# PEER routing: sub-key score matmuls merged into block-diagonal form, PSUM score banks re-laid, and next-head scores issued early on TensorE

A Trainium2 kernel in raw Bass, reviewed for correctness before it was run.

## The reference

~~~python
import jax, jax.numpy as jnp
from jax import lax
import numpy as np
D_MODEL = 1024
BATCH = 1
SEQ = 1024
DEPTH = 1
HEAD_DIM = 64
SWA_Q_HEADS = 8
SWA_KV_HEADS = 2
SWA_GROUP = SWA_Q_HEADS // SWA_KV_HEADS
WINDOW = 128
BLOCK = 128
FOX_HEADS = 8
SWA_WIDTH = SWA_Q_HEADS * HEAD_DIM
SWA_KV_WIDTH = SWA_KV_HEADS * HEAD_DIM
FOX_WIDTH = FOX_HEADS * HEAD_DIM
NUM_BUCKETS = 32
MAX_DISTANCE = 128
PEER_HEADS = 8
N_KEYS = 128
N_EXPERTS = N_KEYS * N_KEYS
PEER_TOPK = 16
PEER_QDIM = 128
PEER_HALF = PEER_QDIM // 2
PEER_CHUNK = 128
N_MOD = 6
EPS = 1e-6
NEG = -1e30
IN_SPLITS = (SWA_WIDTH, SWA_KV_WIDTH, SWA_KV_WIDTH, FOX_WIDTH, FOX_WIDTH, FOX_WIDTH, FOX_HEADS, D_MODEL, D_MODEL)
IN_WIDTH = sum(IN_SPLITS)
IN_OFFSETS = tuple(int(o) for o in np.cumsum(IN_SPLITS)[:-1])
kernel_name = "gated_swa_fox_peer_hybrid"
def _rmsnorm(x, g):
    xf = x.astype(jnp.float32)
    xf = xf * lax.rsqrt(jnp.mean(xf * xf, axis=-1, keepdims=True) + EPS)
    return xf.astype(x.dtype) * g
def _modulate(h, shift, scale):
    return h * (1 + scale[:, None, :]) + shift[:, None, :]
def _t5_bucket(dist):
    dist = np.clip(dist, 0, None)
    max_exact = NUM_BUCKETS // 2
    large = max_exact + (np.log(np.maximum(dist, 1) / max_exact) / np.log(MAX_DISTANCE / max_exact)
                         * (NUM_BUCKETS - max_exact)).astype(np.int32)
    large = np.minimum(large, NUM_BUCKETS - 1)
    return np.where(dist < max_exact, dist, large).astype(np.int32)
def _swa_attention(q, k, v, sinks, rel_bias):
    B, S = q.shape[0], q.shape[1]
    nb = S // BLOCK
    q = q.reshape(B, nb, BLOCK, SWA_KV_HEADS, SWA_GROUP, HEAD_DIM)
    k = k.reshape(B, S, SWA_KV_HEADS, HEAD_DIM)
    v = v.reshape(B, S, SWA_KV_HEADS, HEAD_DIM)
    def band(t):
        tp = jnp.pad(t, ((0, 0), (BLOCK, 0), (0, 0), (0, 0)))
        prev = tp[:, :S].reshape(B, nb, BLOCK, SWA_KV_HEADS, HEAD_DIM)
        return jnp.concatenate([prev, t.reshape(B, nb, BLOCK, SWA_KV_HEADS, HEAD_DIM)], axis=2)
    kb, vb = band(k), band(v)
    logits = jnp.einsum('bnqhgd,bnkhd->bnhgqk', q, kb).astype(jnp.float32) * (HEAD_DIM ** -0.5)
    qi = np.arange(BLOCK)[:, None]
    kj = np.arange(2 * BLOCK)[None, :]
    dist = qi + BLOCK - kj
    in_band = (dist >= 0) & (dist < WINDOW)
    key_exists = (np.arange(nb)[:, None, None] * BLOCK + kj[None] - BLOCK) >= 0
    valid = in_band[None] & key_exists
    bias = rel_bias[_t5_bucket(dist)].astype(jnp.float32)
    bias = jnp.transpose(bias, (2, 0, 1)).reshape(SWA_KV_HEADS, SWA_GROUP, BLOCK, 2 * BLOCK)
    logits = logits + bias[None, None]
    logits = jnp.where(valid[None, :, None, None], logits, NEG)
    sink = jnp.broadcast_to(sinks.astype(jnp.float32).reshape(SWA_KV_HEADS, SWA_GROUP, 1, 1),
                            logits.shape[:-1] + (1,))
    p = jax.nn.softmax(jnp.concatenate([logits, sink], axis=-1), axis=-1)[..., :-1]
    o = jnp.einsum('bnhgqk,bnkhd->bnqhgd', p.astype(v.dtype), vb)
    return o.reshape(B, S, SWA_WIDTH)
def _fox_attention(q, k, v, log_f):
    B, S = q.shape[0], q.shape[1]
    nb = S // BLOCK
    q = q.reshape(B, S, FOX_HEADS, HEAD_DIM)
    k = k.reshape(B, S, FOX_HEADS, HEAD_DIM)
    v = v.reshape(B, S, FOX_HEADS, HEAD_DIM)
    F = jnp.transpose(jnp.cumsum(log_f, axis=1), (0, 2, 1))
    qb = jnp.transpose(q.reshape(B, nb, BLOCK, FOX_HEADS, HEAD_DIM), (1, 0, 2, 3, 4))
    Fb = jnp.transpose(F.reshape(B, FOX_HEADS, nb, BLOCK), (2, 0, 1, 3))
    kpos = jnp.arange(S)
    def block(args):
        qi, Fi, n = args
        s = jnp.einsum('bqhd,bkhd->bhqk', qi, k).astype(jnp.float32) * (HEAD_DIM ** -0.5)
        s = s + Fi[..., :, None] - F[:, :, None, :]
        qpos = n * BLOCK + jnp.arange(BLOCK)
        s = jnp.where((kpos[None, :] <= qpos[:, None])[None, None], s, NEG)
        p = jax.nn.softmax(s, axis=-1)
        return jnp.einsum('bhqk,bkhd->bqhd', p.astype(v.dtype), v)
    out = lax.map(block, (qb, Fb, jnp.arange(nb)))
    return jnp.transpose(out, (1, 0, 2, 3, 4)).reshape(B, S, FOX_WIDTH)
def _peer(h, w_query, sub_keys, expert_down, expert_up):
    B, S, D = h.shape
    ht = h.reshape(-1, PEER_CHUNK, D)
    def chunk(xc):
        T = xc.shape[0]
        q = (xc @ w_query).reshape(T, PEER_HEADS, 2, PEER_HALF)
        s = jnp.einsum('thpd,hpkd->thpk', q, sub_keys).astype(jnp.float32)
        s1, i1 = lax.top_k(s[:, :, 0], PEER_TOPK)
        s2, i2 = lax.top_k(s[:, :, 1], PEER_TOPK)
        cand = (s1[..., :, None] + s2[..., None, :]).reshape(T, PEER_HEADS, PEER_TOPK * PEER_TOPK)
        cidx = (i1[..., :, None] * N_KEYS + i2[..., None, :]).reshape(T, PEER_HEADS, PEER_TOPK * PEER_TOPK)
        top, pos = lax.top_k(cand, PEER_TOPK)
        idx = jnp.take_along_axis(cidx, pos, axis=-1)
        g = jax.nn.softmax(top, axis=-1).astype(xc.dtype)
        u = expert_down[idx]
        act = jax.nn.gelu(jnp.einsum('td,thkd->thk', xc, u), approximate=False)
        vv = expert_up[idx]
        return jnp.einsum('thk,thkd->td', g * act, vv)
    return lax.map(chunk, ht).reshape(B, S, D)
def setup_inputs(seed: int = 0) -> dict:
    key = jax.random.key(seed)
    ks = jax.random.split(key, 20)
    f32 = jnp.float32
    nrm = lambda k, shape, s: jax.random.normal(k, shape, f32) * s
    return {
        "x": nrm(ks[0], (BATCH, SEQ, D_MODEL), 1.0),
        "c": nrm(ks[1], (BATCH, D_MODEL), 1.0),
        "norm_mix_g": 1.0 + nrm(ks[2], (DEPTH, D_MODEL), 0.02),
        "norm_ffn_g": 1.0 + nrm(ks[3], (DEPTH, D_MODEL), 0.02),
        "w_ada": nrm(ks[4], (DEPTH, D_MODEL, N_MOD * D_MODEL), 0.5 * D_MODEL ** -0.5),
        "b_ada": nrm(ks[5], (DEPTH, N_MOD * D_MODEL), 0.02),
        "w_in": nrm(ks[6], (DEPTH, D_MODEL, IN_WIDTH), D_MODEL ** -0.5),
        "b_forget": 2.0 + nrm(ks[7], (DEPTH, FOX_HEADS), 0.5),
        "sinks": nrm(ks[8], (DEPTH, SWA_Q_HEADS), 0.5),
        "w_branch_a": nrm(ks[9], (DEPTH, SWA_WIDTH, D_MODEL), SWA_WIDTH ** -0.5),
        "w_branch_b": nrm(ks[10], (DEPTH, FOX_WIDTH, D_MODEL), FOX_WIDTH ** -0.5),
        "w_out": nrm(ks[11], (DEPTH, D_MODEL, D_MODEL), D_MODEL ** -0.5),
        "rel_bias": nrm(ks[12], (NUM_BUCKETS, SWA_Q_HEADS), 0.5),
        "w_query": nrm(ks[13], (DEPTH, D_MODEL, PEER_HEADS * PEER_QDIM), D_MODEL ** -0.5),
        "sub_keys": nrm(ks[14], (DEPTH, PEER_HEADS, 2, N_KEYS, PEER_HALF), PEER_HALF ** -0.5),
        "expert_down": nrm(ks[15], (DEPTH, N_EXPERTS, D_MODEL), D_MODEL ** -0.5),
        "expert_up": nrm(ks[16], (DEPTH, N_EXPERTS, D_MODEL), 0.3),
        "final_norm_g": 1.0 + nrm(ks[17], (D_MODEL,), 0.02),
    }
def reference(x, c, norm_mix_g, norm_ffn_g, w_ada, b_ada, w_in, b_forget, sinks, w_branch_a,
              w_branch_b, w_out, rel_bias, w_query, sub_keys, expert_down, expert_up, final_norm_g):
    c_act = jax.nn.silu(c)
    for l in range(DEPTH):
        mod = c_act @ w_ada[l] + b_ada[l]
        sh1, sc1, gt1, sh2, sc2, gt2 = jnp.split(mod, N_MOD, axis=-1)
        h = _modulate(_rmsnorm(x, norm_mix_g[l]), sh1, sc1)
        proj = h @ w_in[l]
        qa, ka, va, qb, kb, vb, fl, gla, glb = jnp.split(proj, IN_OFFSETS, axis=-1)
        log_f = jax.nn.log_sigmoid((fl + b_forget[l]).astype(jnp.float32))
        oa = _swa_attention(qa, ka, va, sinks[l], rel_bias)
        ob = _fox_attention(qb, kb, vb, log_f)
        mixed = jax.nn.sigmoid(gla) * (oa @ w_branch_a[l]) + jax.nn.sigmoid(glb) * (ob @ w_branch_b[l])
        x = x + gt1[:, None, :] * (mixed @ w_out[l])
        h2 = _modulate(_rmsnorm(x, norm_ffn_g[l]), sh2, sc2)
        x = x + gt2[:, None, :] * _peer(h2, w_query[l], sub_keys[l], expert_down[l], expert_up[l])
    return _rmsnorm(x, final_norm_g)
_drawn_inputs = setup_inputs
def setup_inputs(seed=0):
    import zlib
    import numpy as np
    out = dict(_drawn_inputs(seed))
    spreads = {}
    factors = {'norm_mix_g': 8.0,
     'norm_ffn_g': 7.541,
     'b_ada': 4.055,
     'b_forget': 2.716,
     'sinks': 104.297,
     'rel_bias': 3.675,
     'final_norm_g': 22.616}
    for name, (base, spread) in spreads.items():
        noise = np.random.default_rng([zlib.crc32(name.encode()), seed]).standard_normal(out[name].shape)
        drawn = base * np.exp(spread * noise) if base else spread * noise
        out[name] = __import__('jax').numpy.asarray(drawn.astype(out[name].dtype))
    for name, factor in factors.items():
        out[name] = (out[name] * factor).astype(out[name].dtype)
    return out
~~~

## The kernel before

This version passed the check below.

Parts that the change does not touch are left out, as marked.

~~~python
from contextlib import ExitStack
import numpy as np
import concourse.bass as bass
from concourse import mybir
F32 = mybir.dt.float32
F32R = mybir.dt.float32r
U32 = mybir.dt.uint32
BF16 = mybir.dt.bfloat16
ALU = mybir.AluOpType
ACT = mybir.ActivationFunctionType
AX = mybir.AxisListType
P = 128
D = 1024
KT = D // P
S = 1024
TT = S // P
HALF = 512
NH = S // HALF
QW = 256
DT = 6
SD = DT * P
GTILES = TT - DT
HD = 64
QKV_CHUNKS = 18
FL_COL = 2304
GATE_COL = 2312
FOX_HEADS = 8
PAIRS = 4
WINDOW = 128
BUCKETS = 32
LINE = 384
PEER_HEADS = 8
TOPK = 16
N_KEYS = 128
TABLE_TOKENS = 64
REGIONS = ((0, 1, 16, 0), (1, 3, 8, 16), (4, 4, 4, 40), (8, 8, 1, 56))
CANDS = 64
N_CHUNKS = N_KEYS
EPS = 1e-6
NEG = -1e30
TAKEN = -3e38
SCALE = HD ** -0.5
SBUF_BASE = 16512
# ... lines 44 to 59 left out
class Memory:
    def __init__(self, nc, ctx):
        self.nc, self.ctx = nc, ctx
        self.psum = ctx.enter_context(nc.psum_tensor("psum", [P, 8, HALF], F32))
# ... lines 64 to 66 left out
    def sem(self, name):
        return self.nc.alloc_semaphore(name)
# ... lines 69 to 71 left out
    def dram(self, name, shape):
        return self.nc.dram_tensor(name, shape, F32, kind="Internal").ap()
# ... lines 74 to 91 left out
def constants(nc, m, t):
    zeroed = m.sem("const_zeroed")
    made = m.sem("const_made")
    with nc.Block() as block:
        @block.gpsimd
        def _(pool):
# ... lines 98 to 105 left out
            nc.gpsimd.iota(t.iota[:], pattern=[[1, P]], base=0, channel_multiplier=0,
                           allow_small_or_imprecise_dtypes=True).then_inc(made, 1)
            pool.wait_ge(made, 3)
class NormEnd:
    UNITS = NH * KT
    FULL = 4
    GRP = TT // NH
    def __init__(self, nc, m, t, name, which, rows, scaled, banks, kb):
        self.nc, self.m, self.t, self.which = nc, m, t, which
        self.rows, self.scaled, self.banks = rows, scaled, banks
# ... lines 116 to 159 left out
def first_norm(nc, m, t, a):
    SLOTS = 4
    BANKS = 6
# ... lines 163 to 187 left out
    GRP = end.GRP
    with nc.Block() as block:
        @block.sync
        def _(sp):
# ... lines 192 to 199 left out
            for src, n in ((a.c, 1), (a.b_ada, 6), (a.norm_mix_g, 1), (a.norm_ffn_g, 1)):
                sp.dma_start(rows[at:at + n * KT, :], src[0].rearrange("(k p) -> k p", p=P)).then_inc(small, 16)
                at += n * KT
            for k in range(2):
# ... lines 204 to 216 left out
        def _(act):
            act.wait_ge(cturned, 1)
            nc.scalar.activation(t.cols[:], m.psum[:, 6, 0:9 * KT], ACT.Copy).then_inc(columns, 1)
            act.wait_ge(columns, 1)
            nc.scalar.activation(sig[:], t.ccol[:], ACT.Sigmoid).then_inc(act_sig, 1)
# ... lines 222 to 273 left out
        def _(pe):
            pe.wait_ge(small, 64)
            nc.tensor.transpose(m.psum[:, 6, 0:9 * KT], rows[:], t.ident[0:9 * KT, 0:9 * KT]).then_inc(cturned, 1)
            for u in range(BANKS):
                end.turn(pe, u)
# ... lines 279 to 292 left out
def projections(nc, m, t, a):
# ... lines 294 to 313 left out
    MODS = 4
    NQ, NG = QKV_CHUNKS, 2 * KT
    FL = NQ + NG
    PART = 512
    with nc.Block() as block:
# ... lines 319 to 338 left out
        def _(act):
            def split(g, u, n=P):
                act.wait_ge(landed[u], (g - u) * 8 + 16)
                if not (isinstance(g, int) and g < 2):
                    act.wait_ge(done, g - 1)
                nc.scalar.activation(w_hi[:, u, :, 0:n], raw[:, u, :, 0:n], ACT.Copy).then_inc(hi, 1)
            def q_step(g, u):
                split(g + 1, 1 - u)
                act.wait_ge(done, g + 1)
                nc.scalar.activation(t.qkvT[:, g], m.psum[:, 2 * u:2 * u + 2], ACT.Copy).then_inc(out, 1)
            def g_step(g, u, last=False):
                if not last:
# ... lines 351 to 543 left out
def attention(nc, m, t):
    JOBS = [(br, par, n if br or not par else TT - 1 - n) for br in (0, 1) for par in (0, 1) for n in range(TT)]
    NJ = len(JOBS)
    NS = sum(1 for j in JOBS if j[0] == 1)
    FOX = NJ - NS
    AHEAD_S = 3
# ... lines 550 to 587 left out
    NGR = before[NJ]
    assert NGR % 2 == 0 and NJ % len(scs) == 0
    NC = NGR // 2
# ... lines 591 to 594 left out
    def copies(eng, copy, mine, sem, i, j):
        for x, grp in enumerate(groups[j]):
            G = before[j] + x
# ... lines 598 to 614 left out
    with nc.Block() as block:
# ... lines 616 to 630 left out
        def _(pool):
            for par in range(2):
                nc.gpsimd.memset(q_st[(1 - par) * HD:(2 - par) * HD, :, par], 0.0).then_inc(q_zero, 1)
            pool.wait_ge(q_zero, 2)
            nc.gpsimd.tensor_copy(k_st[:, 0], t.qkvT[:, 10]).then_inc(k_fox, 1)
            def pair(i, last):
                after(pool, scored, i * NJ)
                hold(pool, t)
# ... lines 639 to 649 left out
        def _(pe):
            for sem in (scored, turned, weighted):
                pe.sem_inc(sem, 1)
            def score(i, j):
                br, par, n = JOBS[j]
                if isinstance(i, int) and i == 0 and j == 0:
# ... lines 656 to 675 left out
            def turn(i, j):
                pe.wait_ge(expd, i * NJ + (j + 1))
                k0 = keys(JOBS[j])[0]
                for x, grp in enumerate(groups[j]):
                    G = before[j] + x
# ... lines 681 to 686 left out
            def weigh(i, j):
                br, par, n = JOBS[j]
                G = before[j + 1]
# ... lines 690 to 697 left out
                mm.then_inc(weighted, 1)
            def pair(i, last):
                for j in range(NJ):
                    run(i, last, j, (score, AHEAD_S), (turn, 1), (weigh, 0))
# ... lines 702 to 706 left out
        def _(act):
# ... lines 708 to 717 left out
            def copy(i, j):
                copies(act, lambda o, x: nc.scalar.activation(o, x, ACT.Copy), 0, copied_a, i, j)
            def stage(br, c, sem):
                for par in range(2):
                    rows = slice(par * HD, (par + 1) * HD)
                    if not isinstance(c, int):
                        hold(act, t)
                    nc.scalar.activation(q_st[rows, br, par], t.qkvT[rows, c], ACT.Copy, scale=SCALE) \
                        .then_inc(sem, 1)
            def pair(i, last):
                for j in range(NJ):
                    run(i, last, j, (exp, AHEAD_S), (copy, 1))
# ... lines 730 to 738 left out
            copy(0, 0)
            pairs(act, pair)
        @block.vector
        def _(dve):
# ... lines 743 to 782 left out
            def divide(i, j):
                br, par, n = JOBS[j]
                dve.wait_ge(inv, i * NJ + (j + 1))
                after(dve, weighted, i * NJ + (j + 1))
                nc.vector.tensor_scalar(t.o[:, 1 - br, n, bass.ds(i * P + par * HD, HD)],
                                        m.psum[:, 6 + j % 2, 0:HD], rc[:, j:j + 1], None, ALU.mult) \
                    .then_inc(normed, 1)
            def pair(i, last):
                for j in range(NJ):
                    run(i, last, j, (maximum, AHEAD_S), (denominator, 0), (negate, AHEAD_S), (invert, 0),
# ... lines 793 to 796 left out
            copy(0, 0)
            pairs(dve, pair)
def mixing(nc, m, t, a):
    KB = 4
# ... lines 801 to 820 left out
    UNITS = 2 * KB * NH
    with nc.Block() as block:
# ... lines 823 to 840 left out
        def _(pe):
# ... lines 842 to 850 left out
            def chunk(g, u):
# ... lines 852 to 854 left out
                for br in range(2):
                    for h in range(NH):
                        cols = slice(h * HALF, (h + 1) * HALF)
                        mm = three_pass(nc, m.psum[:, 4 * u + 2 * br + h],
                                        lambda k: w_hi[:, u, br * KB + k], lambda k: w_lo[:, u, br * KB + k],
# ... lines 860 to 864 left out
        def _(act):
            for x in range(UNITS):
                c, h = divmod(x, NH)
                act.wait_ge(turned, x + 1)
                nc.scalar.activation(oT_hi[:, c, h * HALF:(h + 1) * HALF], m.psum[:, x % 8], ACT.Copy) \
                    .then_inc(o_hi, 1)
            def split(g, u):
                act.wait_ge(landed[u], (g - u) * 16 + 32)
                if not (isinstance(g, int) and g < 2):
                    act.wait_ge(done, g - 1)
                nc.scalar.activation(w_hi[:, u], raw[:, u], ACT.Copy).then_inc(hi, 1)
            def step(g, u, last=False):
                if not last:
                    split(g + 1, 1 - u)
                act.wait_ge(summed, g + 1)
                hold(act, t)
                nc.scalar.activation(t.mixT_hi[:, g], mix[:, u], ACT.Copy).then_inc(m_hi, 1)
            split(0, 0)
            step(0, 0)
# ... lines 884 to 887 left out
            step(KT - 2, 0)
            step(KT - 1, 1, last=True)
        @block.vector
        def _(dve):
            for x in range(UNITS):
                c, h = divmod(x, NH)
                cols = slice(h * HALF, (h + 1) * HALF)
                dve.wait_ge(o_hi, x + 1)
                nc.vector.tensor_tensor(oT_lo[:, c, cols], m.psum[:, x % 8], oT_hi[:, c, cols].bitcast(F32),
# ... lines 897 to 912 left out
        def _(pool):
# ... lines 914 to 926 left out
            step(KT - 2, 0)
            step(KT - 1, 1, last=True)
def out_and_norm(nc, m, t, a):
    SLOTS = 4
    GRP = TT // NH
# ... lines 932 to 955 left out
    with nc.Block() as block:
        @block.sync
        def _(sp):
            for k in range(KT):
# ... lines 960 to 962 left out
                if k >= KT - NH:
                    h = k - (KT - NH)
                    rows = slice(h * GRP * P, (h + 1) * GRP * P)
                    sp.dma_start(x[:, h * GRP:(h + 1) * GRP], a.x[0, rows, :].rearrange("(i p) n -> p i n", p=P)) \
                        .then_inc(x_landed[h], 16)
            for i in range(TT):
                sp.wait_ge(added, 2 * i + 2)
                sp.dma_start(t.x1[i * P:(i + 1) * P, :], x[:, i]).then_inc(stored[i], 16)
            for i in range(TT):
                sp.wait_ge(stored[i], 16)
        @block.scalar
        def _(act):
            for k in range(KT):
                act.wait_ge(w_landed[k % SLOTS], 16 * (k // SLOTS + 1))
                nc.scalar.activation(w_hi[:, k], raw[:, k % SLOTS], ACT.Copy).then_inc(hi, 1)
            for i in range(TT):
                act.wait_ge(added, 2 * i + 2)
# ... lines 980 to 997 left out
        def _(pe):
            def product(b, i, h, k):
                rows = slice(i * P, (i + 1) * P)
                cols = slice(h * HALF, (h + 1) * HALF)
                out = m.psum[:, b]
                nc.tensor.matmul(out, t.mixT_hi[:, k, rows], w_hi[:, k, cols], start=k == 0, stop=False)
                nc.tensor.matmul(out, t.mixT_hi[:, k, rows], w_lo[:, k, cols], start=False, stop=False)
                return nc.tensor.matmul(out, t.mixT_lo[:, k, rows], w_hi[:, k, cols], start=False,
                                        stop=k == KT - 1)
            for k in range(KT):
# ... lines 1008 to 1021 left out
        def _(dve):
            def scale(g):
                c = slice(GRP * g, GRP * g + GRP)
                dve.wait_ge(squared, GRP * (g + 1))
                nc.vector.tensor_scalar(mean[:, c], ssq[:, c], 1.0 / D, EPS, ALU.mult, ALU.add) \
# ... lines 1027 to 1034 left out
            for g in range(NH * TT):
                i, h = divmod(g, NH)
                cols = slice(h * HALF, (h + 1) * HALF)
                dve.wait_ge(done, g + 1)
                if g >= 2:
# ... lines 1040 to 1061 left out
class Ahead:
# ... lines 1063 to 1085 left out
    def split(self, act, n, u):
        act.wait_ge(self.landed[u], (n - u) * 8 + 16)
        at_least(act, self.gelued, n * 2 - 2)
        self.nc.scalar.activation(self.hi[:, u], self.raw[:, u], ACT.Copy).then_inc(self.hi_done, 1)
    def rest(self, pool, n, u):
        pool.wait_ge(self.hi_done, n + 1)
# ... lines 1092 to 1104 left out
        self.nc.scalar.activation(self.out[:, u, cols], psum[:, 0:cols.stop - cols.start], ACT.Gelu) \
            .then_inc(self.gelued, 1)
    def finish(self, sp):
        for u in range(2):
            sp.wait_ge(self.stored[u], 16 * (self.count // 2))
AHEAD_HEADS = 2 * PEER_HEADS
AHEAD_ROUTING = AHEAD_HEADS + 4
AHEAD_TABLE = 48
AHEAD = AHEAD_ROUTING + AHEAD_TABLE
FRESH = N_CHUNKS - AHEAD
def routing(nc, m, t, a):
    HT = TT // 2
    ah = Ahead(nc, m, t, a, "ra_", 0, AHEAD_ROUTING)
    raw = m.at("r_raw", [P, 2, KT, P], 84)
    w_hi = m.at("r_hi", [P, 2, KT, P], 92, F32R)
    w_lo = m.at("r_lo", [P, 2, KT, P], 100, F32R)
    qT = m.at("r_qT", [P, 2, S], 108)
    knat = m.at("r_keys", [P, 2 * PEER_HEADS, HD], 116)
    kT = m.at("r_keysT", [P, PEER_HEADS, P], 120)
    left = m.at("r_left", [P, 4, P], 124)
    best = m.at("r_best", [P, 2, TT, 2, TOPK], 126)
    where = m.at("r_where", [P, 2, TT, 2, TOPK], 128, U32)
    cand = m.at("r_cand", [P, 2, HT, CANDS], 130)
    cleft = m.at("r_cand_left", [P, HT, CANDS], 132)
    low = m.at("r_low_bits", [P, 2, P], 133, U32)
    dec = m.at("r_decoded", [P, 5, P], 158)
    fpos = m.at("r_flat_place", [P, P], 160.5, U32)
    top = m.at("r_top", [P, 2, TT, TOPK], 134)
    pos = m.at("r_pos", [P, 2, TT, TOPK], 135, U32)
    ab = m.at("r_ab", [P, 2, P], 136, U32)
    abf = m.at("r_ab_float", [P, 2, P], 137)
    wf = m.at("r_where_float", [P, TT, 2, TOPK], 138)
    less = m.at("r_less", [P, TT, TOPK], 139)
    ex = m.at("r_exp", [P, TT, TOPK], 139.5)
    rsum = m.at("r_sum", [P, TT], 140)
    rinv = m.at("r_inv", [P, TT], 140.25)
    kst = m.at("r_keys_staged", [P, 2, P], 141)
    hot = m.at("r_hot", [P, 2, TT * TOPK, TOPK], 142)
    landed = [m.sem(f"r_w_landed{i}") for i in range(2)]
    keysl = m.sem("r_keys_landed")
    kturned = m.sem("r_keys_turned")
    kcopied = m.sem("r_keys_copied")
    kstaged = m.sem("r_keys_staged_done")
    hi = m.sem("r_hi_done")
    lo = m.sem("r_lo_done")
    produced = m.sem("r_produced")
    drained = m.sem("r_drained")
    scored = m.sem("r_scored")
    v1 = m.sem("r_first_values")
    x1 = m.sem("r_first_places")
    l1 = m.sem("r_left_made")
    v2 = m.sem("r_second_values")
    x2 = m.sem("r_second_places")
    cd = m.sem("r_cands")
    cv1 = m.sem("r_cand_first")
    cx1 = m.sem("r_cand_first_places")
    cl1 = m.sem("r_cand_left_made")
    cv2 = m.sem("r_cand_second")
    cx2 = m.sem("r_cand_second_places")
    bits = m.sem("r_low_bits_done")
    decd = m.sem("r_decoded_done")
    ints = m.sem("r_ints")
    floats = m.sem("r_floats")
    lessd = m.sem("r_lessed")
    expd = m.sem("r_expd")
    sums = m.sem("r_sums")
    invd = m.sem("r_invd")
    hotd = m.sem("r_hotd")
    vald = m.sem("r_vald")
    outd = m.sem("r_outd")
    H = PEER_HEADS
    N = TT * TOPK
    PAIRS_T = TT // 2
    UNITS = 6
    END_UNIT = H * UNITS
    def score_at(i, s):
        return m.psum[:, 4 + 2 * ((i // 2) % 2) + s, (i % 2) * P:(i % 2 + 1) * P]
    def last(g):
        return isinstance(g, int) and g == H - 1
    with nc.Block() as block:
        @block.sync
        def _(sp):
            sp.dma_start(knat[:], a.sub_keys[0].rearrange("h s k d -> k (h s) d")).then_inc(keysl, 16)
            w_q = a.w_query[0].rearrange("(k p) (c n) -> c p k n", p=P, n=P)
            def load_w(g, u):
                at_least(sp, lo, g - 1)
                sp.dma_start(raw[:, u], w_q[g]).then_inc(landed[u], 16)
            def head(g, u):
                if not (isinstance(g, int) and g >= H - 2):
                    load_w(g + 2, u)
                ah.load(sp, g * 2 + 2, 0)
                ah.store(sp, g * 2, 0)
                ah.load(sp, g * 2 + 3, 1)
                ah.store(sp, g * 2 + 1, 1)
            load_w(0, 0)
            load_w(1, 1)
            ah.load(sp, 0, 0)
            ah.load(sp, 1, 1)
            steps(sp, 0, H, 2, head)
            for n in range(AHEAD_HEADS, AHEAD_ROUTING):
                if n + 2 < AHEAD_ROUTING:
                    ah.load(sp, n + 2, n % 2)
                ah.store(sp, n, n % 2)
            ah.finish(sp)
        @block.tensor
        def _(pe):
            pe.wait_ge(keysl, 16)
            for q in range(2):
                for i in range(4):
                    h = 4 * q + i
                    mm = nc.tensor.transpose(m.psum[:, 2 + q, i * P:(i + 1) * P],
                                             knat[:, 2 * h:2 * h + 2].rearrange("p s d -> p (s d)"), t.ident[:])
                mm.then_inc(kturned, 1)
            pe.wait_ge(kcopied, 2)
            def query(g, u, unit):
                pe.wait_ge(lo, g + 1)
                for h in range(NH):
                    at_least(pe, drained, unit + (h - 1))
                    three_pass(nc, quarters(m.psum[:, h]), lambda k: w_hi[:, u, k], lambda k: w_lo[:, u, k],
                               lambda k: cols_of(t.hT_hi, k, h), lambda k: cols_of(t.hT_lo, k, h), KT) \
                        .then_inc(produced, 1)
            def ahead_half(n, u, h, unit):
                if h == 0:
                    pe.wait_ge(ah.lo_done, n + 1)
                pe.wait_ge(drained, unit - 1)
                for k in range(KT):
                    mm = ah.product(m.psum[:, h], u, h, k)
                mm.then_inc(produced, 1)
            def score(g, u, pair):
                if pair == 0:
                    pe.wait_ge(kstaged, g + 1)
                    pe.wait_ge(drained, g * UNITS + 2)
                if not (isinstance(g, int) and g == 0 and pair < 2):
                    pe.wait_ge(x1, g * 2 * TT + (4 * pair - 4))
                    pe.wait_ge(l1, g * 2 * TT + (4 * pair - 4))
                for i in (2 * pair, 2 * pair + 1):
                    for s in range(2):
                        rows = slice(s * HD, (s + 1) * HD)
                        mm = nc.tensor.matmul(score_at(i, s), qT[rows, u, i * P:(i + 1) * P], kst[rows, u],
                                              start=True, stop=True)
                mm.then_inc(scored, 1)
            def head(g, u):
                unit = g * UNITS + 2
                score(g, u, 0)
                score(g, u, 1)
                ahead_half(g * 2, 0, 0, unit)
                score(g, u, 2)
                ahead_half(g * 2, 0, 1, unit + 1)
                score(g, u, 3)
                ahead_half(g * 2 + 1, 1, 0, unit + 2)
                ahead_half(g * 2 + 1, 1, 1, unit + 3)
                if not last(g):
                    query(g + 1, 1 - u, unit + 4)
            query(0, 0, 0)
            steps(pe, 0, H, 2, head)
            for n in range(AHEAD_HEADS, AHEAD_ROUTING):
                for h in range(NH):
                    ahead_half(n, n % 2, h, END_UNIT + NH * (n - AHEAD_HEADS) + h)
        @block.scalar
        def _(act):
            for q in range(2):
                act.wait_ge(kturned, q + 1)
                nc.scalar.activation(kT[:, 4 * q:4 * q + 4], m.psum[:, 2 + q].rearrange("p (h k) -> p h k", k=P),
                                     ACT.Copy).then_inc(kcopied, 1)
            def split(g, u, unit):
                act.wait_ge(landed[u], (g - u) * 8 + 16)
                at_least(act, produced, unit)
                nc.scalar.activation(w_hi[:, u], raw[:, u], ACT.Copy).then_inc(hi, 1)
            def queries(g, u, unit):
                if not (isinstance(g, int) and g < 2):
                    act.wait_ge(scored, g * PAIRS_T - PAIRS_T)
                hold(act, t)
                nc.scalar.activation(kst[:, u], kT[:, g], ACT.Copy).then_inc(kstaged, 1)
                for h in range(NH):
                    act.wait_ge(produced, unit + (h + 1))
                    nc.scalar.activation(qT[:, u, h * HALF:(h + 1) * HALF], m.psum[:, h], ACT.Copy) \
                        .then_inc(drained, 1)
            def gelu(n, u, h, unit):
                act.wait_ge(produced, unit + 1)
                ah.gelu(act, m.psum[:, h], n, u, h)
                act.wait_ge(ah.gelued, n * 2 + (h + 1))
                act.sem_inc(drained, 1)
            def softmax_exp(g):
                act.wait_ge(lessd, g + 1)
                nc.scalar.activation(ex[:], less[:], ACT.Exp).then_inc(expd, 1)
            def head(g, u):
                unit = g * UNITS + 2
                if not (isinstance(g, int) and g >= H - 2):
                    split(g + 2, u, unit)
                ah.split(act, g * 2 + 1, 1)
                gelu(g * 2, 0, 0, unit)
                gelu(g * 2, 0, 1, unit + 1)
                ah.split(act, g * 2 + 2, 0)
                gelu(g * 2 + 1, 1, 0, unit + 2)
                if not (isinstance(g, int) and g == 0):
                    softmax_exp(g - 1)
                gelu(g * 2 + 1, 1, 1, unit + 3)
                if not last(g):
                    queries(g + 1, 1 - u, unit + 4)
            act.wait_ge(kcopied, 2)
            split(0, 0, 0)
            split(1, 1, 0)
            queries(0, 0, 0)
            ah.split(act, 0, 0)
            steps(act, 0, H, 2, head)
            for n in range(AHEAD_HEADS, AHEAD_ROUTING):
                if n + 1 < AHEAD_ROUTING:
                    ah.split(act, n + 1, (n + 1) % 2)
                for h in range(NH):
                    gelu(n, n % 2, h, END_UNIT + NH * (n - AHEAD_HEADS) + h)
                    if n == AHEAD_ROUTING - 2 and h == 0:
                        softmax_exp(H - 1)
        @block.vector
        def _(dve):
            def held(g):
                if not isinstance(g, int):
                    hold(dve, t)
            def first_level(g, u, pair):
                jobs = [(i, s) for i in (2 * pair, 2 * pair + 1) for s in range(2)]
                def n(i, s):
                    return g * 2 * TT + (2 * i + s + 1)
                lf = {(i, s): left[:, 2 * (i % 2) + s] for i, s in jobs}
                if not (isinstance(g, int) and g < 2) and pair == 0:
                    dve.wait_ge(outd, g * 3 - 3)
                for i, s in jobs:
                    if s == 0 and i % 2 == 0:
                        dve.wait_ge(scored, g * PAIRS_T + (pair + 1))
                        held(g)
                    nc.vector.max(best[:, u, i, s, 0:8], score_at(i, s)).then_inc(v1, 1)
                for i, s in jobs:
                    dve.wait_ge(v1, n(i, s))
                    held(g)
                    nc.vector.max_index(where[:, u, i, s, 0:8], best[:, u, i, s, 0:8], score_at(i, s)) \
                        .then_inc(x1, 1)
                for i, s in jobs:
                    if not (isinstance(g, int) and g == 0 and pair == 0):
                        dve.wait_ge(x2, n(i, s) - 4)
                        held(g)
                    nc.vector.match_replace(lf[i, s], best[:, u, i, s, 0:8], score_at(i, s), TAKEN).then_inc(l1, 1)
                for i, s in jobs:
                    dve.wait_ge(l1, n(i, s))
                    held(g)
                    nc.vector.max(best[:, u, i, s, 8:16], lf[i, s]).then_inc(v2, 1)
# ... lines 1348 to 1351 left out
            def second_level(g, u, hf):
# ... lines 1353 to 1359 left out
                held(g)
                mine = slice(HT * hf, HT * hf + HT)
                for first, rows, w, at in REGIONS:
                    s1 = best[:, u, mine, 0, first:first + rows].unsqueeze(3).to_broadcast([P, HT, rows, w])
                    s2 = best[:, u, mine, 1, 0:w].unsqueeze(2).to_broadcast([P, HT, rows, w])
                    nc.vector.tensor_tensor(
                        cand[:, hf, :, at:at + rows * w].rearrange("p t (x y) -> p t x y", y=w), s1, s2,
                        ALU.add).then_inc(cd, 1)
                dve.wait_ge(cd, g * 2 * len(REGIONS) + len(REGIONS) * (hf + 1))
# ... lines 1369 to 1438 left out
                        .then_inc(outd, 1)
            def head(g, u):
                before = not (isinstance(g, int) and g == 0)
                first_level(g, u, 0)
                if before:
                    second_level(g - 1, 1 - u, 1)
                    places(g - 1, 1 - u)
                first_level(g, u, 1)
                first_level(g, u, 2)
                first_level(g, u, 3)
                second_level(g, u, 0)
                if before:
                    results(g - 1)
            steps(dve, 0, H, 2, head)
            second_level(H - 1, (H - 1) % 2, 1)
            places(H - 1, (H - 1) % 2)
            results(H - 1)
        @block.gpsimd
        def _(pool):
            def rest(g, u):
                pool.wait_ge(hi, g + 1)
                nc.gpsimd.tensor_tensor(w_lo[:, u], raw[:, u], w_hi[:, u].bitcast(F32), ALU.subtract) \
                    .then_inc(lo, 1)
            def chosen(g):
                pool.wait_ge(hotd, g * 2 + 2)
                for s in range(2):
                    lists = wf[:, :, s, :].unsqueeze(2).to_broadcast([P, TT, TOPK, TOPK])
                    both = hot[:, s].rearrange("p (i k) j -> p i k j", k=TOPK)
                    nc.gpsimd.tensor_tensor(both, both, lists, ALU.mult).then_inc(vald, 1)
            def head(g, u):
                ah.rest(pool, g * 2 + 1, 1)
                if not (isinstance(g, int) and g >= H - 2):
                    rest(g + 2, u)
                ah.rest(pool, g * 2 + 2, 0)
                if not (isinstance(g, int) and g == 0):
                    chosen(g - 1)
            rest(0, 0)
            rest(1, 1)
            ah.rest(pool, 0, 0)
            steps(pool, 0, H, 2, head)
            for n in range(AHEAD_HEADS + 1, AHEAD_ROUTING):
                ah.rest(pool, n, n % 2)
            chosen(H - 1)
def gate_table(nc, m, t, a):
    ah = Ahead(nc, m, t, a, "ga_", AHEAD_ROUTING, AHEAD_TABLE)
    TB = TABLE_TOKENS
    GT = 4
    STEPS = AHEAD_TABLE
    GS = SD // GT // STEPS
    BS = TB // GT // GS
    out = m.at("g_table", [P, 2, P, TB], 84)
    rT = m.at("g_routeT", [P, 3, SD], 148)
    g_hi = m.at("g_hi", [P, SD], 157, F32R)
    g_lo = m.at("g_lo", [P, SD], 160, F32R)
    hot = m.at("g_hot", [P, 2, 3, GT, P], 192, F32R)
    hot1 = m.at("g_hot1", [P, 2, GT, P], 204, BF16)
    rows_made = m.sem("g_rows_made")
    rows_copied = m.sem("g_rows_copied")
    kept = m.sem("g_route_kept")
    turned = m.sem("g_turned")
    copied = m.sem("g_copied")
    hi = m.sem("g_hi_done")
    lo = m.sem("g_lo_done")
    hot1_d = m.sem("g_hot1_done")
    hot_d = m.sem("g_hot_done")
    hot_hi_d = m.sem("g_hot_hi_done")
    hotlo_d = m.sem("g_hotlo_done")
    done = m.sem("g_done")
    out_s = m.sem("g_out")
    a_done = m.sem("g_ahead_done")
    stored = t.table_stored
    def last(n):
        return isinstance(n, int) and n == STEPS - 1
    def cols(x, tok, n):
        return x[:, tok:tok + n] if isinstance(tok, int) else x[:, bass.ds(tok, n)]
    with nc.Block() as block:
        @block.tensor
        def _(pe):
# ... lines 1517 to 1535 left out
            def group(g, y):
# ... lines 1537 to 1539 left out
                for c in range(GT):
                    o = m.psum[:, 4 + y % 4, c * P:(c + 1) * P]
                    nc.tensor.matmul(o, hot[:, y % 2, 0, c], hot[:, y % 2, 1, c], start=True, stop=False)
                    mm = nc.tensor.matmul(o, hot[:, y % 2, 0, c], hot[:, y % 2, 2, c], start=False, stop=True)
                mm.then_inc(done, 1)
            def step(n, u):
# ... lines 1546 to 1612 left out
        def _(act):
            ah.split(act, 0, 0)
            for w in range(GTILES):
                for q in range(2):
                    act.wait_ge(rows_made, 2 * w + q + 1)
                    nc.scalar.activation(t.hrows[:, w, q * HALF:(q + 1) * HALF], m.psum[:, 2 + q], ACT.Copy) \
                        .then_inc(rows_copied, 1)
            act.wait_ge(copied, 6)
            nc.scalar.activation(g_hi[:], rT[:, 2], ACT.Copy).then_inc(hi, 1)
            def step(n, q):
                u, buf = q % 2, q // BS
                if q % BS == 0:
                    at_least(act, stored[buf], (n - q) * (16 // (2 * BS)))
                for y in range(GS):
# ... lines 1627 to 1629 left out
                    nc.scalar.activation(out[:, buf, :, tok:tok + GT],
                                         m.psum[:, 4 + y % 4].rearrange("p (c e) -> p e c", e=P), ACT.Copy) \
                        .then_inc(out_s, 1)
                    if y == 1 and not last(n):
# ... lines 1634 to 1639 left out
        def _(sp):
            def step(n, q):
# ... lines 1642 to 1645 left out
                if q % BS == BS - 1:
                    sp.wait_ge(out_s, n * GS + GS)
                    tok = (n + 1) * (GS * GT) - TB
                    words = slice(tok * P, (tok + TB) * P) if isinstance(tok, int) else bass.ds(tok * P, TB * P)
                    sp.dma_start(t.table[:, words], out[:, buf].rearrange("p e c -> p (e c)")) \
                        .then_inc(stored[buf], 16)
# ... lines 1652 to 1655 left out
def experts(nc, m, t, a, out):
    NG = N_CHUNKS
    GROUPS = 2 * DT
    PER = GROUPS // 2
    BANKS = PER
    RING = 4
    SLOTS = GTILES * P
    TAIL = NG - 2 * FRESH
    ORDER = [DT + w for w in range(GTILES)] + list(range(DT))
# ... lines 1665 to 1719 left out
    GRP = TT // NH
    def every(eng, body):
# ... lines 1722 to 1724 left out
        def looped_eights(first, last, down, w):
            with eng.Fori(first, last) as i:
                eight(i * 8, i * 4, i * 2, down, w)
        eight(0, 0, 0, True, 0)
        looped_eights(1, 4, True, 0)
        looped_eights(4, 8, True, 1)
        eight(64, 32, 16, False, 0)
        looped_eights(9, 12, False, 0)
# ... lines 1733 to 1752 left out
    with nc.Block() as block:
        @block.sync
        def _(sp):
            def rows(src, g):
                return src[0, g * P:(g + 1) * P, :] if isinstance(g, int) else src[0, bass.ds(g * P, P), :]
            def plane(src, g):
# ... lines 1759 to 1771 left out
            def load_up(g, u, c):
                at_least(sp, u_lo, g - 1)
                sp.dma_start(Uraw[:, u], rows(a.expert_up, c)).then_inc(u_land[u], 16)
            def load_table(g, u, c):
                at_least(sp, w_lo, g - 1)
# ... lines 1777 to 1805 left out
            for p in range(TT):
                i = ORDER[p]
                sp.dma_start(x1_of(p), t.x1[i * P:(i + 1) * P, :]).then_inc(x_land[p], 16)
            for p in range(TT):
                i = ORDER[p]
# ... lines 1811 to 1815 left out
        def _(pe):
# ... lines 1817 to 1824 left out
            def up_part(g, q):
                c, pair = q % 2, 2 * ((q // 2 % 2) ^ 1)
                pe.wait_ge(w_lo, g - c)
                pe.wait_ge(u_lo, g - c)
                for x in range(PER):
                    at_least(pe, acc_d, g * PER + (x - 2 * PER - BANKS + 1))
                    j = PER * c + x
                    rows = slice((j // 2) * P, (j // 2 + 1) * P)
                    cols = slice((j % 2) * HALF, (j % 2 + 1) * HALF)
                    three_pass(nc, m.psum[:, 2 + x % BANKS], lambda k: W_hi[:, pair + k, rows],
                               lambda k: W_lo[:, pair + k, rows], lambda k: U_hi[:, pair + k, cols],
                               lambda k: U_lo[:, pair + k, cols], 2).then_inc(b_grp, 1)
            def step(g, f, e, q, down, w):
                if is_fresh(g, q):
# ... lines 1839 to 1845 left out
        def _(act):
            def downT(f):
                act.wait_ge(l_land[0], f * 16 + 16)
                at_least(act, a_done, f * 2)
                nc.scalar.activation(DT_hi[:], left[0][:], ACT.Copy).then_inc(dt_hi, 1)
            def row_gelu(g, e, q):
                act.wait_ge(r_used, g * 4)
# ... lines 1853 to 1855 left out
            def step(g, f, e, q, down, w):
# ... lines 1857 to 1868 left out
                if not (isinstance(g, int) and g < 4):
                    act.wait_ge(b_grp, g * PER - PER * (q % 2 + 2))
                nc.scalar.activation(W_hi[:, q % 4], Gc[:, q % 2], ACT.Copy).then_inc(w_hi, 1)
                act.wait_ge(u_land[q % 2], (g - q % 2) * 8 + 16)
                nc.scalar.activation(U_hi[:, q % 4], Uraw[:, q % 2], ACT.Copy).then_inc(u_hi, 1)
            downT(0)
            every(act, step)
# ... lines 1876 to 1888 left out
        def _(dve):
# ... lines 1890 to 1900 left out
            def add(g, q, x):
                J = g * PER + (x - 2 * PER)
# ... lines 1903 to 2145 left out
_INS = ["x", "c", "norm_mix_g", "norm_ffn_g", "w_ada", "b_ada", "w_in", "b_forget", "sinks", "w_branch_a",
        "w_branch_b", "w_out", "rel_bias", "w_query", "sub_keys", "expert_down", "expert_up", "final_norm_g"]
def kernel(**inputs):
# ... lines 2149 to 2157 left out
    for name, arr in given.items():
        arrays[f"in_{name}"] = arr
        args[name] = nc.dram_tensor(f"in_{name}", arr.shape, _mybir.dt.from_np(arr.dtype),
# ... lines 2161 to 2163 left out
    lc = nc.dram_tensor("line_const", line.shape, _mybir.dt.float32, kind="ExternalInput").ap()
    out = nc.dram_tensor("out", (1, S, D), _mybir.dt.float32, kind="ExternalOutput").ap()
# ... lines 2166 to 2169 left out
~~~

## The change

Each token tile's two half-query score products become one matmul. It runs the full 128-row query against a staged key tile that holds the two sub-key sets on a block diagonal, with zeros written once elsewhere. Each pair of token tiles gets its own PSUM bank, so all four pairs of a head can be in flight. TensorE can then issue the first three pairs of the next head right after that head's query projection, so VectorE's top-k work does not wait at the head boundary.

~~~diff
--- before.py
+++ after.py
@@ -1137,15 +1137,16 @@
     less = m.at("r_less", [P, TT, TOPK], 139)
     ex = m.at("r_exp", [P, TT, TOPK], 139.5)
     rsum = m.at("r_sum", [P, TT], 140)
     rinv = m.at("r_inv", [P, TT], 140.25)
-    kst = m.at("r_keys_staged", [P, 2, P], 141)
+    kst = m.at("r_keys_staged", [P, 2, 2, P], 161)
     hot = m.at("r_hot", [P, 2, TT * TOPK, TOPK], 142)
     landed = [m.sem(f"r_w_landed{i}") for i in range(2)]
     keysl = m.sem("r_keys_landed")
     kturned = m.sem("r_keys_turned")
     kcopied = m.sem("r_keys_copied")
     kstaged = m.sem("r_keys_staged_done")
+    kzeroed = m.sem("r_keys_staged_zeroed")
     hi = m.sem("r_hi_done")
     lo = m.sem("r_lo_done")
     produced = m.sem("r_produced")
     drained = m.sem("r_drained")
@@ -1177,9 +1178,9 @@
     PAIRS_T = TT // 2
     UNITS = 6
     END_UNIT = H * UNITS
     def score_at(i, s):
-        return m.psum[:, 4 + 2 * ((i // 2) % 2) + s, (i % 2) * P:(i % 2 + 1) * P]
+        return m.psum[:, 4 + i // 2, (2 * (i % 2) + s) * P:(2 * (i % 2) + s + 1) * P]
     def last(g):
         return isinstance(g, int) and g == H - 1
     with nc.Block() as block:
         @block.sync
@@ -1231,32 +1232,32 @@
                     mm = ah.product(m.psum[:, h], u, h, k)
                 mm.then_inc(produced, 1)
             def score(g, u, pair):
                 if pair == 0:
-                    pe.wait_ge(kstaged, g + 1)
+                    pe.wait_ge(kstaged, g * 2 + 2)
                     pe.wait_ge(drained, g * UNITS + 2)
-                if not (isinstance(g, int) and g == 0 and pair < 2):
-                    pe.wait_ge(x1, g * 2 * TT + (4 * pair - 4))
-                    pe.wait_ge(l1, g * 2 * TT + (4 * pair - 4))
+                if not (isinstance(g, int) and g == 0):
+                    pe.wait_ge(x1, g * 2 * TT + (4 * pair + 4 - 2 * TT))
+                    pe.wait_ge(l1, g * 2 * TT + (4 * pair + 4 - 2 * TT))
                 for i in (2 * pair, 2 * pair + 1):
-                    for s in range(2):
-                        rows = slice(s * HD, (s + 1) * HD)
-                        mm = nc.tensor.matmul(score_at(i, s), qT[rows, u, i * P:(i + 1) * P], kst[rows, u],
-                                              start=True, stop=True)
+                    both = m.psum[:, 4 + pair, (i % 2) * 2 * P:(i % 2 + 1) * 2 * P]
+                    mm = nc.tensor.matmul(both, qT[:, u, i * P:(i + 1) * P], kst[:, u].rearrange("p s k -> p (s k)"),
+                                          start=True, stop=True)
                 mm.then_inc(scored, 1)
             def head(g, u):
                 unit = g * UNITS + 2
-                score(g, u, 0)
-                score(g, u, 1)
+                score(g, u, 3)
                 ahead_half(g * 2, 0, 0, unit)
-                score(g, u, 2)
                 ahead_half(g * 2, 0, 1, unit + 1)
-                score(g, u, 3)
                 ahead_half(g * 2 + 1, 1, 0, unit + 2)
                 ahead_half(g * 2 + 1, 1, 1, unit + 3)
                 if not last(g):
                     query(g + 1, 1 - u, unit + 4)
+                    for pair in range(3):
+                        score(g + 1, 1 - u, pair)
             query(0, 0, 0)
+            for pair in range(3):
+                score(0, 0, pair)
             steps(pe, 0, H, 2, head)
             for n in range(AHEAD_HEADS, AHEAD_ROUTING):
                 for h in range(NH):
                     ahead_half(n, n % 2, h, END_UNIT + NH * (n - AHEAD_HEADS) + h)
@@ -1273,9 +1274,11 @@
             def queries(g, u, unit):
                 if not (isinstance(g, int) and g < 2):
                     act.wait_ge(scored, g * PAIRS_T - PAIRS_T)
                 hold(act, t)
-                nc.scalar.activation(kst[:, u], kT[:, g], ACT.Copy).then_inc(kstaged, 1)
+                for s in range(2):
+                    rows = slice(s * HD, (s + 1) * HD)
+                    nc.scalar.activation(kst[rows, u, s], kT[rows, g], ACT.Copy).then_inc(kstaged, 1)
                 for h in range(NH):
                     act.wait_ge(produced, unit + (h + 1))
                     nc.scalar.activation(qT[:, u, h * HALF:(h + 1) * HALF], m.psum[:, h], ACT.Copy) \
                         .then_inc(drained, 1)
@@ -1301,8 +1304,9 @@
                 gelu(g * 2 + 1, 1, 1, unit + 3)
                 if not last(g):
                     queries(g + 1, 1 - u, unit + 4)
             act.wait_ge(kcopied, 2)
+            act.wait_ge(kzeroed, 1)
             split(0, 0, 0)
             split(1, 1, 0)
             queries(0, 0, 0)
             ah.split(act, 0, 0)
@@ -1471,8 +1475,9 @@
                     rest(g + 2, u)
                 ah.rest(pool, g * 2 + 2, 0)
                 if not (isinstance(g, int) and g == 0):
                     chosen(g - 1)
+            nc.gpsimd.memset(kst[:], 0.0).then_inc(kzeroed, 1)
             rest(0, 0)
             rest(1, 1)
             ah.rest(pool, 0, 0)
             steps(pool, 0, H, 2, head)
~~~

## The check

The check is the build for the chip, then a run in the instruction-level simulator with its race detector on. The run must end, and the outputs must be finite and agree with the reference within bounds. The ways it can end:

A. it passes
B. a data race: two accesses to the same memory (SBUF, PSUM or DRAM) that nothing orders, a PSUM bank conflict among them
C. a semaphore race: a wait that different increments can meet, or an increment or clear that is not ordered with a wait and can change what the wait sees
D. deadlock or hang: instructions wait on each other for ever, whether the build finds the cycle, the simulator stops, or the run times out
E. NaN or inf turns up in an output or on the way
F. wrong values: finite, but they differ from the reference by more than the check allows
G. a read of memory that was never written or still holds another tile's data, or an access out of bounds
H. the build refuses the kernel: no space, an operand or instruction that the hardware rules do not allow, or a check of the builder such as low-precision accumulation
I. the chip stops the program with an error

## The review, before the run

**Layout.** `both` covers bank `4 + pair`, columns `(i % 2) * 256` to `+256`. `score_at(i, s)` is bank `4 + i // 2`, columns `(2 * (i % 2) + s) * 128`. With k ordered `(s k)`, the s half lands where VectorE reads it. The output is 256 fp32 columns inside one bank. Two `start=True` matmuls share a bank with no accumulation between them, as before.

**Block diagonal.** `kT` holds `(s d)` on partitions. ACT writes `kst[rows, u, s]` from `kT[rows, g]` on the same partitions, and the off-diagonal blocks stay zero from the one Pool memset. Both operands are fp32, so the added terms are exact zeros. Slot u's diagonal is rewritten in the same place each time.

**kst order.** The chain is Pool memset, `kzeroed`, `act.wait_ge(kzeroed, 1)`, ACT copies, `kstaged`, PE. There are two increments per head, and the wait is `g * 2 + 2`. Reuse in `queries(g)` waits `scored >= 4g - 4`, which means all four pairs of head g-2. PE still issues scores in order (0,0..2), (0,3), (1,0..2), (1,3), so `scored = 4g + pair + 1` holds for VectorE and ACT alike. The same wait covers `qT[:, u]`.

**SBUF space.** `kst` is 2 KiB at 161–163. `dec` ends at 160.5 and `fpos` at 161. The `Ahead` buffers are not shown. The same class, with no address argument, runs in `gate_table` beside `g_lo` at 160–163, so it should not lie there. Long-lived `t` buffers are excluded by the same argument.

**PSUM reuse.** `score(g, pair)` for g ≥ 1 waits x1 and l1 at `16g + 4*pair + 4 - 16`. For g=1, pair 0 that is 4, and for pair 3 it is 16. These are exactly the four `max_index` and four `match_replace` of the same pair in the previous head. The `max` reads precede through `v1`. Head 0 needs no wait. Visible routing code uses banks 0–1 for queries and ahead work and 2–3 for key transposes, so 4–7 are free for scores.

**Deadlock.**
- At the end of PE head g, `score(g+1, 0)` waits `drained >= 6(g+1)+2`. That count is the two query copies plus six per head. ACT reaches them after four gelus, whose products PE has already issued.
- ACT's `softmax_exp(g-1)` sits before them and needs VectorE head g. Up to `places(g-1)`, VectorE needs only scores of head g. The last of these, `score(g,u,3)`, is issued at the start of PE head g.
- `score(g+1, 2)` needs `first_level(g, 2)`, whose scores were issued one head earlier.
- Pool's `chosen(g-1)` needs ACT splits that depend on query products and ahead halves of head g or earlier.
- `results(g-1)` comes after all first levels of head g, so it does not block `score(g+1, ·)`.
- No cycle found. The last head skips the query and early scores, and the total is 32 `scored` increments.

**Loop values.** `g + 1` was already passed to `query`. Negative constants such as -12 occur only with g ≥ 1, where the sum is positive.

**Instruction forms.** The 64-partition activation with a register index matches `stage`'s `t.qkvT[rows, c]`. One difference is that `stage` calls `hold` before each copy, while here one `hold` precedes two. The second copy follows no register wait, and `q_step` copies with a register index and no `hold`, so this looks harmless.

**Uninitialised reads.** The memset covers both slots and all blocks. All 128 rows of `qT` are copied. Both 256-column halves of a bank are written before `scored`.

**Least trust.** The placement at 161 against unseen buffers deserves the least trust, followed by the extra semaphore and the single `hold`.

A 84, B 4, C 1, D 3, E 1, F 2, G 1, H 3, I 1.

Forecast: A

## The result

The version passed the check. It also gave the right result on a Trainium2 chip.

## An earlier try

An earlier version of this change failed with a data race:

~~~text
PsumBankConflict: PSUM bank conflict (core 0): PE WRITE(psum) and the earlier PE WRITE(psum) both use PSUM bank 4, partitions 0-31, and nothing orders them: the earlier instruction is PE instruction #3815 and engine PE is only synchronized with PE instructions through #3814. PSUM collision: two Tensor Engine matmuls from different row tiles (stationary operands at SBUF partitions 0 and 64, tiling mode 64x128) write the same PSUM bank quadrant (partitions 0-127 and 0-127) without ordering. The PE array runs different row tiles of one tiling mode concurrently; on trn2 this is NRT error 1004 (PSUM_COLLISION) at 4 or more fp32 columns per matmul and silently wrong sums at 1-2 columns. Order the two with a semaphore wait, or put them on different banks. (neuron-cc's scheduler fences such pairs, in a pass concourse does not run; Tile serializes the accesses to each PSUM bank.)
Prior Instruction I-6419 :  PE Matmult wait:S[r_drained]>=2 out=[dt.float32@psum_set+2048:[[4096, 128], [1, 128]]] in=[dt.float32@r_keys_staged_6189_set:[[256, 64], [1, 128]], dt.float32@r_qT_6169_set:[[2048, 64], [1, 128]]] start_tensor_calc=True stop_tensor_calc=True tile_size=(64, 128) tile_position=(0, 0) 
[cut]
~~~

From that version to this one:

~~~diff
--- before.py
+++ after.py
@@ -1132,25 +1132,26 @@
     top = m.at("r_top", [P, 2, TT, TOPK], 134)
     pos = m.at("r_pos", [P, 2, TT, TOPK], 135, U32)
     ab = m.at("r_ab", [P, 2, P], 136, U32)
     abf = m.at("r_ab_float", [P, 2, P], 137)
     wf = m.at("r_where_float", [P, TT, 2, TOPK], 138)
     less = m.at("r_less", [P, TT, TOPK], 139)
     ex = m.at("r_exp", [P, TT, TOPK], 139.5)
     rsum = m.at("r_sum", [P, TT], 140)
     rinv = m.at("r_inv", [P, TT], 140.25)
-    kst = m.at("r_keys_staged", [P, 2, P], 141)
+    kst = m.at("r_keys_staged", [P, 2, 2, P], 161)
     hot = m.at("r_hot", [P, 2, TT * TOPK, TOPK], 142)
     landed = [m.sem(f"r_w_landed{i}") for i in range(2)]
     keysl = m.sem("r_keys_landed")
     kturned = m.sem("r_keys_turned")
     kcopied = m.sem("r_keys_copied")
     kstaged = m.sem("r_keys_staged_done")
+    kzeroed = m.sem("r_keys_staged_zeroed")
     hi = m.sem("r_hi_done")
     lo = m.sem("r_lo_done")
     produced = m.sem("r_produced")
     drained = m.sem("r_drained")
     scored = m.sem("r_scored")
     v1 = m.sem("r_first_values")
     x1 = m.sem("r_first_places")
     l1 = m.sem("r_left_made")
     v2 = m.sem("r_second_values")
@@ -1226,28 +1227,27 @@
             def ahead_half(n, u, h, unit):
                 if h == 0:
                     pe.wait_ge(ah.lo_done, n + 1)
                 pe.wait_ge(drained, unit - 1)
                 for k in range(KT):
                     mm = ah.product(m.psum[:, h], u, h, k)
                 mm.then_inc(produced, 1)
             def score(g, u, pair):
                 if pair == 0:
-                    pe.wait_ge(kstaged, g + 1)
+                    pe.wait_ge(kstaged, g * 2 + 2)
                     pe.wait_ge(drained, g * UNITS + 2)
                 if not (isinstance(g, int) and g == 0):
                     pe.wait_ge(x1, g * 2 * TT + (4 * pair + 4 - 2 * TT))
                     pe.wait_ge(l1, g * 2 * TT + (4 * pair + 4 - 2 * TT))
                 for i in (2 * pair, 2 * pair + 1):
-                    for s in range(2):
-                        rows = slice(s * HD, (s + 1) * HD)
-                        mm = nc.tensor.matmul(score_at(i, s), qT[rows, u, i * P:(i + 1) * P], kst[rows, u],
-                                              start=True, stop=True)
+                    both = m.psum[:, 4 + pair, (i % 2) * 2 * P:(i % 2 + 1) * 2 * P]
+                    mm = nc.tensor.matmul(both, qT[:, u, i * P:(i + 1) * P], kst[:, u].rearrange("p s k -> p (s k)"),
+                                          start=True, stop=True)
                 mm.then_inc(scored, 1)
             def head(g, u):
                 unit = g * UNITS + 2
                 score(g, u, 3)
                 ahead_half(g * 2, 0, 0, unit)
                 ahead_half(g * 2, 0, 1, unit + 1)
                 ahead_half(g * 2 + 1, 1, 0, unit + 2)
                 ahead_half(g * 2 + 1, 1, 1, unit + 3)
                 if not last(g):
@@ -1269,19 +1269,21 @@
                                      ACT.Copy).then_inc(kcopied, 1)
             def split(g, u, unit):
                 act.wait_ge(landed[u], (g - u) * 8 + 16)
                 at_least(act, produced, unit)
                 nc.scalar.activation(w_hi[:, u], raw[:, u], ACT.Copy).then_inc(hi, 1)
             def queries(g, u, unit):
                 if not (isinstance(g, int) and g < 2):
                     act.wait_ge(scored, g * PAIRS_T - PAIRS_T)
                 hold(act, t)
-                nc.scalar.activation(kst[:, u], kT[:, g], ACT.Copy).then_inc(kstaged, 1)
+                for s in range(2):
+                    rows = slice(s * HD, (s + 1) * HD)
+                    nc.scalar.activation(kst[rows, u, s], kT[rows, g], ACT.Copy).then_inc(kstaged, 1)
                 for h in range(NH):
                     act.wait_ge(produced, unit + (h + 1))
                     nc.scalar.activation(qT[:, u, h * HALF:(h + 1) * HALF], m.psum[:, h], ACT.Copy) \
                         .then_inc(drained, 1)
             def gelu(n, u, h, unit):
                 act.wait_ge(produced, unit + 1)
                 ah.gelu(act, m.psum[:, h], n, u, h)
                 act.wait_ge(ah.gelued, n * 2 + (h + 1))
                 act.sem_inc(drained, 1)
@@ -1297,18 +1299,19 @@
                 gelu(g * 2, 0, 1, unit + 1)
                 ah.split(act, g * 2 + 2, 0)
                 gelu(g * 2 + 1, 1, 0, unit + 2)
                 if not (isinstance(g, int) and g == 0):
                     softmax_exp(g - 1)
                 gelu(g * 2 + 1, 1, 1, unit + 3)
                 if not last(g):
                     queries(g + 1, 1 - u, unit + 4)
             act.wait_ge(kcopied, 2)
+            act.wait_ge(kzeroed, 1)
             split(0, 0, 0)
             split(1, 1, 0)
             queries(0, 0, 0)
             ah.split(act, 0, 0)
             steps(act, 0, H, 2, head)
             for n in range(AHEAD_HEADS, AHEAD_ROUTING):
                 if n + 1 < AHEAD_ROUTING:
                     ah.split(act, n + 1, (n + 1) % 2)
                 for h in range(NH):
@@ -1467,18 +1470,19 @@
                     both = hot[:, s].rearrange("p (i k) j -> p i k j", k=TOPK)
                     nc.gpsimd.tensor_tensor(both, both, lists, ALU.mult).then_inc(vald, 1)
             def head(g, u):
                 ah.rest(pool, g * 2 + 1, 1)
                 if not (isinstance(g, int) and g >= H - 2):
                     rest(g + 2, u)
                 ah.rest(pool, g * 2 + 2, 0)
                 if not (isinstance(g, int) and g == 0):
                     chosen(g - 1)
+            nc.gpsimd.memset(kst[:], 0.0).then_inc(kzeroed, 1)
             rest(0, 0)
             rest(1, 1)
             ah.rest(pool, 0, 0)
             steps(pool, 0, H, 2, head)
             for n in range(AHEAD_HEADS + 1, AHEAD_ROUTING):
                 ah.rest(pool, n, n % 2)
             chosen(H - 1)
 def gate_table(nc, m, t, a):
     ah = Ahead(nc, m, t, a, "ga_", AHEAD_ROUTING, AHEAD_TABLE)
~~~

## Which parts matter

Each of these was run through the same check:

- the change without its part at lines 1235 to 1244 (from `pe.wait_ge(kstaged, g + 1)`) of the kernel before: was refused by the build ("AssertionError: matmul output free dimension mismatch: expected 256 (rhs free dimension), but got 128 /   line 71, in stage: fn(self.nc, self, *args) /   line 1210, in routing: @block.tensor")
- the change without its part at lines 1305 to 1475 (from `split(0, 0, 0)`) of the kernel before: read memory that it had not written, or went out of bounds ("RuntimeError: Attempt to read data for sbuf tensor r_keys_staged_6189 (id: 120) accessed memory that's potentially conflicting with /   - mixT_lo_70 (line 66, ")

## Why

**One row tile per bank.** The riskiest step is the new `score_at`. It puts both `s` halves of a pair in bank `4 + i // 2`, where the version before kept them in separate banks through `+ s`. The earlier try used this layout with the old 64-row products and failed. The tool named two matmuls "from different row tiles (stationary operands at SBUF partitions 0 and 64, tiling mode 64x128)" on bank 4.

The printed prior instruction waits `S[r_drained]>=2` and writes at `psum_set+2048`. That offset is 4 × 512, the first column of bank 4, so it is head 0, pair 0, `i = 0`, `s = 0`. The other product has its stationary operand at partition 64, so it is an `s = 1` product. The page "PSUM — Partial Sum Buffer" of the Trainium skill says that row tiles of one mode must not write one bank and quadrant together, and that nothing in hardware holds them apart.

This version removes the second row tile. `qT[:, u, i * P:(i + 1) * P]` starts at partition 0 and spans 128 rows, so every score matmul uses the whole array height. The two matmuls left in a bank come from the same tile and write disjoint 256-column halves.

**Zeros off the diagonal.** With 128 contracted rows, the `s = 0` columns also take in rows 64 to 127. They are right only if `kst` is zero there. ACT writes only `kst[rows, u, s]`, so `nc.gpsimd.memset(kst[:], 0.0)` is the only writer of the other two blocks, and every head reuses them. With the memset and its wait left out, the simulator stopped on a read of `r_keys_staged` whose bytes conflict with `mixT_lo`. The place at 161 therefore still holds bytes of `mixT_lo`, whose last printed use is in `out_and_norm`, until the memset. That run removed both lines at once, so it does not show what the wait alone contributes. By reading, `act.wait_ge(kzeroed, 1)` keeps the memset from landing on top of ACT's first diagonal copies.

**Operand shapes.** With the old waits and matmul body kept and the new `kst` in place, the build refused: "expected 256 (rhs free dimension), but got 128". The old body as written cannot take the wider tile.

**Space.** The tile grew from 1 to 2 KiB. At 141 it would have run into `hot` at 142. At 161 it starts where `fpos` ends (160.5 + 0.5).

**Bank reuse.** From head 1 on, pair `p` waits `x1` and `l1` at `16g + 4p + 4 - 16`. That count is the four `max_index` and four `match_replace` of the same pair one head earlier. Without the `+ 4` the wait would stop one pair short, and PE could write a bank VectorE still reads (not run).

**Early issue.** PE issues (0,0..2), (0,3), (1,0..2), (1,3), so `scored` still rises in pair order. At the end of head 0, `score(1, ·)` needs `drained` at 8. That is two query copies, four gelus and two more query copies, and ACT reaches all of them without those scores. `kstaged` rises by two per head and is awaited at `g * 2 + 2`. Issuing the next head's pairs ahead of pair 3 would let `scored` satisfy VectorE's wait for the wrong pair (not run).

**Not settled.** No run isolates the reuse counts, the `drained` and `kstaged` waits, the single `hold` before two copies, or the address 161 against tiles whose definitions are left out. The pass and the chip run cover them only as a whole.

## On a chip

The result states that this version also gave the right result on a Trainium2 chip, so the pass carried over in that run. The PSUM page of the Trainium skill says that the hardware does not arbitrate bank collisions, so other timings rest on the orderings read in the code; nothing shown measures them.

## The review in hindsight

The forecast A was right. The counting decided it: the `x1`/`l1` wait matched to the same pair one head earlier, `drained >= 6(g+1)+2` traced through ACT, and `scored` shown to stay in order. "The memset covers both slots and all blocks" closed the uninitialised read that the run without the memset exposed.

There is one real gap. On the shared bank the review says "Two `start=True` matmuls share a bank with no accumulation between them, as before". That answers the written-bits question. It does not ask whether the writers come from one row tile. The old code kept the two 64-row products in separate banks through `+ s`, and the new `score_at` dropped that. In this version the two halves do not collide because the full-height `qT[:, u, ...]` operand replaced `qT[rows, u, ...]`, and the review treats that merge as a matter of exact zeros. The start partitions 0 and 64 in the old `rows` slice would have shown the hazard.

"Long-lived `t` buffers are excluded by the same argument" also covers only tiles that stay live into `gate_table`. The run shows that `mixT_lo` does share those bytes, and the passing run found no harm in it: its last printed use is in `out_and_norm`, and the memset overwrites the bytes before PE reads them.

## What to carry to other kernels

When PSUM outputs are re-laid so that products once in separate banks share one, check the start partition of every stationary operand. Two row tiles that write one bank and quadrant with nothing ordering them can collide even though both run on TensorE. Merging them into one full-height matmul over a block-diagonal operand removes the collision, but it makes the off-diagonal blocks real inputs. Those blocks need zeros written before the first read, and the output and operand shapes must change in the same step.
